# A change to a kernel

A Trainium2 kernel in raw Bass. Each change is traced through the code before it is run; then its result is given, and at the end why.

## The inputs

From the reference program:

~~~python
D_MODEL = 1024
BATCH = 1
SEQ = 256
DEPTH = 2
CHUNK = 64
N_A_LAYERS = DEPTH // 2
N_B_LAYERS = DEPTH - N_A_LAYERS
RWKV_HEAD = 64
RWKV_HEADS = D_MODEL // RWKV_HEAD
DECAY_LORA = 64
A_LORA = 64
GATE_LORA = 160
LNX_EPS = 64e-5
DA_HEAD_DIM = 64
DA_HEADS = D_MODEL // (2 * DA_HEAD_DIM)
DA_V_DIM = 2 * DA_HEAD_DIM
ROPE_DIM = DA_HEAD_DIM // 4
ROPE_THETA = 500000.0
Q_BLOCK = 128
SUBLN_EPS = 1e-5
D_FF = ((8 * D_MODEL + 3 * 256 - 1) // (3 * 256)) * 256
NORM_EPS = 1e-6
DEPTH_2 = 1
GRID_W = 64
CTX_LEN = 256
HG_DIM = 128
HG_WIDTH = D_MODEL // 2
HG_HEADS = HG_WIDTH // HG_DIM
MLP_WIDTH = D_MODEL - HG_WIDTH
MLP_HEADS = 4
MLP_DIM = MLP_WIDTH // MLP_HEADS
MLP_CHUNK = 128
SCAN_CHUNK = 32
MIX_WIDTH = HG_WIDTH + MLP_WIDTH
PROJ_WIDTH = 5 * HG_WIDTH + 2 * MLP_WIDTH
D_FF_2 = 2816
CONV_W = 3
EPS = 1e-6
_drawn_inputs = setup_inputs
def setup_inputs(seed=0):
    out = dict(first_inputs(seed))
    for name, value in second_inputs(seed + 1).items():
        if name != "x":
            out[name + "_2"] = value
    return out
def setup_inputs(seed=0):
    import zlib
    import numpy as np
    out = dict(_drawn_inputs(seed))
    spreads = {}
    factors = {'rw_w1': 3.411,
     'rw_w2': 3.428,
     'rw_lnx_w': 4.044,
     'kv_g': 3.62,
     'k_norm_g': 5.536,
     'da_q_norm_g': 5.339,
     'da_lam_q2': 3.422,
     'da_subln_g': 5.789,
     'ctx_2': 8.0,
     'c_ctx_2': 8.0,
     'b_ada_2': 3.47,
     'norm_mix_2': 2.689,
     'norm_ffn_2': 2.844,
     'hg_norm_2': 6.037,
     'sgu_norm_g_2': 4.995,
     'sgu_norm_b_2': 8.0,
     'b_spatial_2': 5.621,
     'conv_b_2': 8.0}
    for name, (base, spread) in spreads.items():
        noise = np.random.default_rng([zlib.crc32(name.encode()), seed]).standard_normal(out[name].shape)
        drawn = base * np.exp(spread * noise) if base else spread * noise
        out[name] = __import__('jax').numpy.asarray(drawn.astype(out[name].dtype))
    for name, factor in factors.items():
        out[name] = (out[name] * factor).astype(out[name].dtype)
    return out
~~~

## The kernel

This version passes the check below. Parts that the changes do not touch are left out, as marked.

~~~python
import concourse.bass as bass
from concourse import mybir
from contextlib import ExitStack
import math
import numpy as np
F32 = mybir.dt.float32
F32R = mybir.dt.float32r
I32 = mybir.dt.int32
ALU = mybir.AluOpType
ACT = mybir.ActivationFunctionType
AXX = mybir.AxisListType.X
P = 128
D = 1024
KT = D // P
S = 256
TT = S // P
CH = 64
FF = 2816
FT = FF // P
# ... lines 20 to 34 left out
NBANK = 8
# ... lines 36 to 78 left out
def stream():
    out = []
    def wide(stage, n, name=None, first=0):
        out.extend((stage, i, half, "wide", W_AT[name or stage][0] + first + i) for i in range(n) for half in range(2))
    def ffn(n):
        for c in range(PAIR_N):
            out.extend((f"gu{n}", c, half, "wide", W_AT[f"gu{n}"][0] + c) for half in range(2))
            if c >= LAG:
                out.append((f"dn{n}", c - LAG, 0, "down", PAIR_N * n + c - LAG))
        out.extend((f"dn{n}", c, 0, "down", PAIR_N * n + c) for c in range(PAIR_N - LAG, PAIR_N))
    wide("k", 2)
    wide("lora1", 1)
    for stage, i, half in (("v", 0, 0), ("v", 0, 1), ("r", 0, 0), ("v", 1, 0), ("v", 1, 1), ("r", 0, 1), ("r", 1, 0), ("r", 1, 1)):
# ... lines 92 to 113 left out
    if stage in ("v", "av", "ctx") or (stage == "in" and i in IN_TOKENS):
        return KT // 2, 512
    return KT, S
def build(nc, wide, down, x_t, ctx_t, cols, cons, rows, w_sp, out):
    with ExitStack() as ctx:
        place_of = {}
        sbuf_at = [(nc.sbuf_base + 63) // 64 * 64]
        def sb(name, shape, dt=F32):
            place_of[name] = sbuf_at[0]
            sbuf_at[0] += (math.prod(shape[1:]) * 4 + 63) // 64 * 64
            return nc.alloc_sbuf_tensor_at(name, shape, dt, offset=place_of[name])
# ... lines 125 to 127 left out
        def sem(name):
            if name not in sems:
                sems[name] = ctx.enter_context(nc.semaphore(name))
            return sems[name]
        ring = sb("ring", [P, RING, HALF])
        high = sb("high", [P, HIGHS, HALF], F32R)
        resid = sb("resid", [P, KT, S])
        col = sb("col", [P, NCOL])
# ... lines 136 to 141 stand in the diff
        part = [rounded(f"part{i}", f"buf{i}", [P, KT, S]) for i in range(12)]
        banks = [ctx.enter_context(nc.psum_tensor(f"bank{i}", [P, 512], F32)) for i in range(NBANK)]
        def pcol(name, i=0, n=1):
            return col[:, COL_AT[name][0] + i:COL_AT[name][0] + i + n]
# ... lines 146 to 149 left out
        def piece(t, j):
            return flat(t)[:, 512 * j:512 * (j + 1)]
# ... lines 152 to 155 left out
        ident = const("ident")
        jobs = {}
        uses = [0] * NBANK
        turn = {}
        def place_at(key, b):
            jobs[key] = (b, uses[b])
            uses[b] += 1
        def place(key, among=tuple(range(NBANK))):
            turn[among] = turn.get(among, -1) + 1
            place_at(key, among[turn[among] % len(among)])
# ... lines 166 to 170 left out
        def unit_job(stage, i, half, key):
            unit_end[UNIT_NO[(stage, i, half)]] = key
        def plan_proj(name):
            for c in range(2):
                for j in range(2):
                    place((name, 2 * c + j))
                    unit_job(name, c, j, (name, 2 * c + j))
        def plan_tokens(stage, c, keys, among=tuple(range(NBANK))):
# ... lines 179 to 204 left out
        for cb in range(KT):
# ... lines 206 to 242 left out
        place_at(("yc", 3), 4)
        place_at(("yvar", 3), 5)
# ... lines 245 to 258 stand in the diff
                place((n, j), among)
        plan_tokens("av", 1, [("av", 2), ("av", 3)], (2, 3))
# ... lines 261 to 278 left out
                for j in range(3):
                    place(("aosum", j), HEAD_BANKS)
# ... lines 281 to 287 stand in the diff
        def plan_in(d, half):
            if d in IN_TOKENS:
# ... lines 290 to 329 left out
        free = [sem(f"bank_free{b}") for b in range(NBANK)]
        slot_full = [sem(f"slot_full{r}") for r in range(RING)]
        def bank_of(key):
            return banks[jobs[key][0]]
        def wait_full(eng, key):
            b, use = jobs[key]
            eng.wait_ge(full[b], use + 1)
        def wait_freed(eng, key):
            b, use = jobs[key]
            eng.wait_ge(free[b], use + 1)
# ... lines 340 to 353 left out
            def go(self, ins):
                self.n += 1
                ins.then_inc(self.sem, 1)
# ... lines 357 to 361 left out
        def spread(ap, shape):
            return ap.unsqueeze(1).to_broadcast(shape)
# ... lines 364 to 374 left out
        def value_of(name):
            return buf[LOW_BUF[name]]
        def low_of(name):
            return part[LOW_BUF[name]]
        def high_of(name):
            return part[HIGH_BUF[name]]
        def part_value(name, j):
            return 4 * SPLITS.index(name) + j + 1
# ... lines 383 to 397 left out
        NORM_SQ = [buf[4], buf[9], buf[9], buf[9], buf[10], buf[9], buf[10], buf[9]]
        ak_t, aq_t, ao_t = buf[4], buf[6], buf[9]
        k_sq, q_sq, ao_sq = buf[7], buf[9], buf[3]
        av_tok = buf[5][:, :, :].rearrange("p (t a) b -> p t (a b)", t=TT)
        turn_t = buf[8]
        prob = buf[7][:, :, :].rearrange("p (w i q) n -> p w i (q n)", w=2, i=2)
        Q_COLS = [slice(0, P), slice(P, 3 * P)]
        prob_t = buf[8][:, :, :].rearrange("p (w a) n -> p w (a n)", w=2)
        def act_value(f):
            return buf[2][:, f % ACTS, :]
        def act_low(f):
            return part[2][:, f % ACTS, :]
        def act_high(f):
            return part[5][:, f % ACTS, :]
        def wait_act_slot(eng, n, f):
            if f >= ACTS:
# ... lines 414 to 419 stand in the diff
        f_c = work[:, 0, :, :].rearrange("p (d t) n -> p d t n", d=2)
        v_c = work[:, 1, 0:2, :]
        k_c = buf[10][:, :, :].rearrange("p (d t a) n -> p d t (a n)", d=2, t=TT)
# ... lines 423 to 436 left out
        gain = tiny[:, 112:136]
# ... lines 438 to 441 left out
        sums = tiny[:, 176:184].rearrange("p (w n) -> p w n", w=2)
        lam_t = tiny[:, 184:186]
        neg_lam = tiny[:, 186:187]
# ... lines 445 to 450 stand in the diff
        HG_SCALE = float(P) ** -0.5
        def ada_w(c, half):
            return flat(buf[(9 if c < ADA_BOTH else 3) + half]).rearrange("p (e n) -> p e n", n=D)
        silu_row = flat(buf[7]).rearrange("p (c n) -> p c n", c=2)
        def load_c(eng, n):
            at = ROW_AT["c"][0]
            eng.dma_start(silu_row[:, 0:n, :].rearrange("p c n -> p (c n)"), rows[0:1, at:at + n * D].partition_broadcast(P)).then_inc(sem("c_in"), 16)
        def load_x(eng, j):
            eng.dma_start(resid[:, 2 * j:2 * j + 2, :], x_t[:, 2 * j:2 * j + 2, :]).then_inc(sem(f"x_in{j}"), 16)
        with nc.Block() as block:
            @block.sync
            def _(sp):
# ... lines 463 to 468 left out
                for u, (stage, i, half, which, at) in enumerate(UNITS):
# ... lines 470 to 476 left out
                    if which == "down":
                        src = down[at].rearrange("p (k n) -> p k n", n=n)
                    elif n == S:
                        src = wide[at].rearrange("p (k n) -> p k n", k=KT)[:, :, n * half:n * (half + 1)]
                    else:
                        src = wide[at][:, k * n * half:k * n * (half + 1)].rearrange("p (k n) -> p k n", n=n)
                    sp.dma_start(unit_views(u)[0], src).then_inc(slot_full[u % RING], 16)
                for t in range(KT):
                    sp.wait_ge(sem("out_ready"), t + 1)
                    sp.dma_start(out[:, t, :], resid[:, t, :]).then_inc(sem("out_done"), 16)
                sp.wait_ge(sem("out_done"), 16 * KT)
            @block.tensor
            def _(pe):
                mm = nc.tensor.matmul
                def open_bank(key):
                    b, use = jobs[key]
                    if use > 0:
                        pe.wait_ge(free[b], use)
                    return banks[b]
                def close(ins, key):
                    ins.then_inc(full[jobs[key][0]], 1)
                def arrived(stage, i, half):
                    u = UNIT_NO[(stage, i, half)]
                    pe.wait_ge(sem("unit_low"), u + 1)
                    if stage in SHARED:
                        pe.wait_ge(sem("unit_low_rest"), FT * SHARED.index(stage) + 2 * i + half + 1)
# ... lines 503 to 510 left out
                def wait_part(name, kt):
                    pe.wait_ge(sem("part_low"), part_value(name, kt // 2))
                def norm(n):
                    bank = open_bank(("norm", n))
                    for kt in range(KT):
                        if kt % 2 == 0:
                            pe.wait_ge(sem("norm_sq"), 4 * n + kt // 2 + 1)
                        last = mm(bank[:, 0:S], const("ones"), NORM_SQ[n][:, kt, :], start=kt == 0, stop=kt == KT - 1)
                    close(last, ("norm", n))
# ... lines 520 to 525 left out
                def unit_columns(bank, w, x, first):
# ... lines 527 to 529 left out
                    for kt in range(KT):
                        wait_part(x, kt)
                        for half in range(2):
# ... lines 533 to 544 stand in the diff
                        if not half:
                            for t in range(TT):
                                open_bank(keys[t])
# ... lines 548 to 563 left out
                def gate_up(n, c):
                    for i in range(2):
                        w = arrived(f"gu{n}", c, i)
# ... lines 567 to 572 stand in the diff
                    mm(bank, wh, act_high(f), start=f == 0 and cb % 2 == 0, stop=False, skip_group_check=True)
                    mm(bank, wh, act_low(f), start=False, stop=False, skip_group_check=True)
                    return mm(bank, wl, act_high(f), start=False, stop=f == FT - 1, skip_group_check=True)
                def down_pair(n, c):
# ... lines 577 to 580 left out
                    for f in (2 * c, 2 * c + 1):
                        pe.wait_ge(sem("act_ready"), FT * n + f + 1)
# ... lines 583 to 585 left out
                def feed_forward(n, after_gate=lambda c: None, after_first=lambda: None):
# ... lines 587 to 592 left out
                    for cb in range(KT):
                        if cb == 1:
                            after_first()
                        for f in range(FT - 2 * LAG, FT):
                            if cb == 0:
                                pe.wait_ge(sem("act_ready"), FT * n + f + 1)
# ... lines 599 to 609 left out
                for i, (c0, m, src) in enumerate([(0, 64, 1), (64, 64, 2), (128, 128, 3), (256, 32, 3)]):
                    bank = open_bank(("l1", i))
                    for kt in range(KT):
                        pe.wait_ge(sem("mix_in"), 4 * (src - 1) + kt // 2 + 1)
# ... lines 614 to 690 left out
                for p, pair in enumerate(PAIRS):
# ... lines 692 to 755 left out
                    for what in ("q0", "sa0", "st", "q1", "sa1", "yt"):
                        for g in pair:
# ... lines 758 to 791 left out
                            else:
                                for hd in range(2):
                                    o = hd * CH
                                    for c in range(2):
                                        dst = bank[o:o + CH, c * P:(c + 1) * P]
# ... lines 797 to 809 left out
                for i in (1, 2):
                    o_tiles(i, range(0, 6))
# ... lines 812 to 827 stand in the diff
                tokens("av", 1, [("av", 2), ("av", 3)], "hkv", False)
                def scores_of(h):
# ... lines 830 to 847 left out
                def context(pieces):
                    for d, half, t in pieces:
# ... lines 850 to 852 left out
                        for k in range(KT // 2):
                            kt = KT // 2 * half + k
                            wait_part("hc", kt)
                            last = split_mm(bank[:, :], tile_of("hc", kt, slice(t * P, (t + 1) * P)), [z[:, k, :] for z in w], kt == 0, kt == KT - 1)
# ... lines 857 to 867 left out
                for i in range(4):
                    wait_freed(pe, ("av", i))
# ... lines 870 to 880 left out
                            sum_heads(j)
# ... lines 882 to 888 stand in the diff
                        for d in range(2):
# ... lines 890 to 973 left out
                for j in range(2):
                    bank = open_bank(("go", j))
                    for i in range(2):
                        h = 2 * j + i
                        dst = bank[:, i * S:(i + 1) * S]
# ... lines 979 to 998 left out
            def _(eng):
# ... lines 1000 to 1004 left out
                def release(ins, key):
                    ins.then_inc(free[jobs[key][0]], 1)
                def split_to(n):
                    while done[0] < min(n, len(UNITS)):
                        u = done[0]
                        done[0] += 1
                        if UNITS[u][0] == "lora1":
                            eng.wait_ge(sem("unit_high"), u)
                            eng.sem_inc(sem("unit_high"), 1)
# ... lines 1014 to 1018 left out
                        act_(hi, raw, ACT.Copy).then_inc(sem("unit_high"), 1)
                def ahead(stage, i, half):
                    split_to(UNIT_NO[(stage, i, half)] + HIGHS + 1)
                def part_of(name, j):
                    eng.wait_ge(sem("part_raw"), part_value(name, j))
                    act_(piece(high_of(name), j), piece(value_of(name), j), ACT.Copy).then_inc(sem("part_high"), 1)
                def parts(name):
                    for j in range(4):
# ... lines 1027 to 1037 stand in the diff
                    root(n)
                def proj_out(name, dst):
                    for j in range(4):
# ... lines 1041 to 1051 stand in the diff
                    for key, dst in jobs_out:
                        wait_full(eng, key)
                        release(act_(dst, bank_of(key)[:, :], ACT.Ln, scale=1.0 / n, bias=eps), key)
                    for key, dst in jobs_out:
# ... lines 1056 to 1083 stand in the diff
                for j in (0, 1):
                    load_x(eng, j)
# ... lines 1086 to 1121 left out
                def key_square(p):
                    eng.wait_ge(sem("kk_ready"), p + 1)
                    act_(piece(b_t, p), piece(kk_t, p), ACT.Square).then_inc(sem("kk_sq"), 1)
# ... lines 1125 to 1167 left out
                for p, pair in enumerate(PAIRS):
# ... lines 1169 to 1207 left out
                    for what in ("q0", "sa0", "q1", "sa1", "yt"):
                        for g in pair:
                            key = (what, g)
                            wait_full(eng, key)
                            if what == "yt":
                                dst, src = y_t[:, g, :], bank_of(key)[:, 0:S]
                            else:
                                i = {"q0": 0, "sa0": 1, "q1": 3}.get(what)
                                dst = work[:, g % 2, 3, 0:P] if i is None else work[:, g % 2, 0, i * P:(i + 1) * P]
                                src = bank_of(key)[:, 0:P]
# ... lines 1218 to 1230 left out
                y_square(3)
                part_of("y", 2)
# ... lines 1233 to 1248 stand in the diff
                def silu_of(n):
                    eng.wait_ge(sem("c_in"), 16 * (3 - n))
                    act_(silu_row[:, 0:n, :], silu_row[:, 0:n, :], ACT.Silu).then_inc(sem("silu_c"), 1)
                def context_norm(c):
                    if c == 0:
                        silu_of(2)
                    if c == 9:
                        eng.wait_ge(sem("ctx_in"), 16)
                        eng.wait_ge(sem("ada_done"), 2 * ADA_BOTH)
                        for j in range(4):
# ... lines 1259 to 1283 stand in the diff
                    wait_freed(eng, ("ao", 2 * j))
                    wait_freed(eng, ("ao", 2 * j + 1))
                    act_(piece(ao_sq, j), piece(ao_t, j), ACT.Square).then_inc(sem("ao_sq"), 1)
# ... lines 1287 to 1291 left out
                def exps(h):
# ... lines 1293 to 1295 left out
                    for i in range(2):
                        key = ("s", h, i)
                        for qt in range(2):
                            n = 2 * qt + i
                            ins = act_(prob[:, h % 2, i, Q_COLS[qt]], bank_of(key)[:, Q_COLS[qt]], ACT.Exp, scale=ISS,
                                       bias=mx[:, h % 2, n:n + 1], accum_out=sums[:, h % 2, n:n + 1])
# ... lines 1302 to 1324 left out
                part_of("ao", 1)
                part_of("ao", 2)
# ... lines 1327 to 1334 stand in the diff
                    if c == 0:
                        silu_of(1)
                    if c == 1:
# ... lines 1338 to 1340 left out
                        act_(ck, cf, ACT.Sigmoid, scale=-1.0).then_inc(sem("gate_k"), 1)
                        eng.wait_ge(sem("gate_abs"), 1)
                        own.step(act_(c_log, c_log, ACT.Exp, scale=-1.0))
                        act_(c_log, c_log, ACT.Ln, bias=one_col).then_inc(sem("gate_log1p"), 1)
# ... lines 1345 to 1410 left out
                    act_(gate_tmp(f), gate_tmp(f), ACT.Gelu).then_inc(sem("gate"), 1)
                for f in range(FT):
# ... lines 1413 to 1419 left out
                    act_(gate_tmp(f), bank_of(key)[:, S:2 * S], ACT.Identity, scale=pcol("conv_w", 9 * f + TAPS.index((1, 1))),
                         bias=pcol("conv_b", f)).then_inc(sem("tap_in"), 1)
# ... lines 1422 to 1485 left out
            def _(eng):
# ... lines 1487 to 1489 left out
                def release(ins, key):
                    ins.then_inc(free[jobs[key][0]], 1)
                def split_to(n):
                    while done[0] < min(n, len(UNITS)):
                        u = done[0]
                        done[0] += 1
                        if UNITS[u][0] == "lora1":
                            eng.wait_ge(sem("unit_low"), u)
                            eng.sem_inc(sem("unit_low"), 1)
# ... lines 1499 to 1503 left out
                        v.tensor_tensor(low, raw, hi.bitcast(F32), ALU.subtract).then_inc(sem("unit_low"), 1)
                def ahead(stage, i, half):
                    split_to(UNIT_NO[(stage, i, half)] + HIGHS + 1)
                def low_piece(name, j):
                    eng.wait_ge(sem("part_high"), part_value(name, j))
                    v.tensor_tensor(piece(low_of(name), j), piece(value_of(name), j), piece(high_of(name), j).bitcast(F32), ALU.subtract).then_inc(sem("part_low"), 1)
# ... lines 1510 to 1512 left out
                def emit(ins, kt):
                    if kt % 2:
                        ins.then_inc(sem("part_raw"), 1)
                    else:
# ... lines 1517 to 1543 stand in the diff
                    for c in range(PAIR_N - LAG, PAIR_N):
                        ahead(f"dn{n}", c, 0)
                def plain_add(cb, bank):
                    return v.tensor_tensor(resid[:, cb, :], resid[:, cb, :], bank, ALU.add)
                def gated(n, f, cols):
                    key = ("gu", n, f)
# ... lines 1550 to 1564 stand in the diff
                sq = NORM_SQ[0]
                eng.wait_ge(sem("norm_sq"), 2)
                own.go(v.tensor_tensor(piece(sq, 0), piece(sq, 0), piece(sq, 1), ALU.add))
# ... lines 1568 to 1570 left out
                v.tensor_tensor(sq[:, 0, :], sq[:, 0, :], sq[:, 1, :], ALU.add).then_inc(sem("x_squares"), 1)
# ... lines 1572 to 1575 left out
                def shifted(j):
                    two = slice(2 * j, 2 * j + 2)
# ... lines 1578 to 1621 left out
                eng.wait_ge(sem("part_raw"), part_value("mix4", 3))
# ... lines 1623 to 1627 left out
                def keys_raw(p):
                    for kt in of_pair(p):
                        ins = v.tensor_scalar(kk_t[:, kt, :], k_t[:, kt, :], pcol("k_k", kt), None, ALU.mult)
# ... lines 1631 to 1644 left out
                def decay_ends(p):
                    own.settle()
                    two = slice(2 * p, 2 * p + 2)
# ... lines 1648 to 1695 left out
                    v.tensor_tensor(piece(y_t, j), piece(y_t, j), piece(g_t, j), ALU.mult).then_inc(sem("part_raw"), 1)
# ... lines 1697 to 1720 left out
                for p, pair in enumerate(PAIRS):
# ... lines 1722 to 1789 left out
                    elif p == 3:
# ... lines 1791 to 1794 left out
                        low_piece("y", 1)
                        gate_out(3)
# ... lines 1797 to 1803 stand in the diff
                    eng.wait_ge(sem("silu_c"), 1 if c < ADA_BOTH else 2)
                    for e in range(2):
# ... lines 1806 to 1809 left out
                    eng.sem_inc(sem("ada_done"), 1)
                def modulation_out(c, n):
                    at = 4 * c
                    m = 2 if c < ADA_BOTH else 1
                    own.step(v.tensor_tensor(ada[:, at:at + 4 * n, 0:m], ada[:, at:at + 4 * n, 0:m],
                                             pcol("b_ada", at, 4 * n).unsqueeze(2).to_broadcast([P, 4 * n, m]), ALU.add))
# ... lines 1816 to 1825 stand in the diff
                        own.settle()
                        for kt in (2 * j, 2 * j + 1):
                            emit(v.tensor_scalar(value_of(name)[:, kt, :], value_of(name)[:, kt, :], ada[:, 8 * part + kt, which:which + 1], None,
                                                 ALU.add), kt)
                    low_piece(name, 3)
# ... lines 1831 to 1853 stand in the diff
                    eng.wait_ge(sem("head_root"), 4 * i + 4)
                    v.scalar_tensor_tensor(flat(z), flat(z), pcol(("k_norm", "q_norm")[i]), flat(rs), ALU.mult, ALU.mult)\
# ... lines 1856 to 1862 left out
                def rope_keys():
# ... lines 1864 to 1868 left out
                    v.tensor_tensor(flat(ak_t), flat(ak_t), flat(turn_t), ALU.add).then_inc(sem("roped"), 1)
                    eng.wait_ge(sem("roped"), 1)
                def rope_queries(j):
# ... lines 1872 to 1875 left out
                    v.tensor_tensor(piece(aq_t, j), piece(aq_t, j), piece(turn_t, j), ALU.add).then_inc(sem("roped"), 1)
# ... lines 1877 to 1940 left out
                low_piece("ao", 1)
                low_piece("ao", 2)
# ... lines 1943 to 1949 stand in the diff
                        modulation(f - 2 + 2 * ADA_BOTH)
# ... lines 1951 to 1956 left out
                    if c == 2:
                        eng.wait_ge(sem("gate_log1p"), 1)
                        eng.wait_ge(sem("gate_k"), 1)
                        v.scalar_tensor_tensor(cf, cf, 0.0, c_log, ALU.min, ALU.subtract).then_inc(sem("ctx_log"), 1)
                    if c == 6:
                        for d in range(2):
# ... lines 1963 to 1969 stand in the diff
                down_resid(1, plain_add)
                norm_root(5)
                modulated(resid, "hx", 0, 0, 0)
# ... lines 1973 to 1975 left out
                for d in (1, 2):
# ... lines 1977 to 1981 left out
                    ins = v.scalar_tensor_tensor(reach_q[:, four, :], q_x, HG_SCALE, f_x[:, four, :], ALU.mult, ALU.mult)
                    own.go(ins) if d == 1 else ins.then_inc(sem("reach_ready"), 1)
                    if d == 1:
                        ahead("in", d, 1)
                v.tensor_tensor(k_sum, reach_k[:, 0:4, :], reach_k[:, 4:8, :], ALU.add).then_inc(sem("diag_ready"), 1)
# ... lines 1987 to 2042 left out
                def spatial_out():
                    for j in range(2):
                        key = ("z", j)
                        wait_full(eng, key)
                        for i in range(2):
                            h = 2 * j + i
                            dst = mix_t[:, h, :].rearrange("p (t n) -> p t n", t=TT)
                            ins = v.tensor_tensor(dst, bank_of(key)[:, i * S:(i + 1) * S].rearrange("p (t n) -> p t n", t=TT),
# ... lines 2051 to 2055 left out
                        v.tensor_tensor(piece(mix_t, j), piece(mix_t, j), piece(u_x, j), ALU.mult).then_inc(sem("part_raw"), 1)
# ... lines 2057 to 2092 left out
                    v.tensor_tensor(piece(mix_t, 2 + j), piece(o_t, j), piece(gate_x, j), ALU.mult).then_inc(sem("part_raw"), 1)
# ... lines 2094 to 2217 left out
~~~

## The check

Each version is built for the chip and then run in the instruction-level simulator with its race detector on. The run must end, and the outputs must be finite and agree with the reference within bounds. A version can fail by a data race, a semaphore race, a deadlock, NaN or inf, wrong values, a read of memory that it has not written, or a refusal by the build. The simulator fills memory that was never written with NaN and refuses most reads of bytes that still belong to an earlier tile.

## Change 1, to the kernel above

~~~diff
--- before.py
+++ after.py
@@ -136,6 +136,7 @@
         con = sb("con", [P, NCON])
         buf = [sb(f"buf{i}", [P, KT, S]) for i in range(12)]
         rstd = sb("rstd", [P, S])
+        rstd_c = sb("rstd_c", [P, S])
         tiny = sb("tiny", [P, 640])
         work = sb("work", [P, 2, 4, 512])
         ring_r = rounded("ring_r", "ring", [P, RING, HALF])
@@ -245,14 +246,19 @@
         for i in range(4):
             place_at(("o", i), (6, 7, 0, 1)[i])
             unit_job("o", i // 2, i % 2, ("o", i))
-        place(("norm", 1))
+        place_at(("norm", 1), 0)
         plan_ffn(0, lambda c: [("norm", 2)] if c == 10 else ())
+        place(("ak", 0))
         place(("norm", 3))
-        plan_proj("ak")
+        for i in range(1, 4):
+            place(("ak", i))
+        for i in range(4):
+            unit_job("ak", i // 2, i % 2, ("ak", i))
         plan_proj("aq")
         for n in ("aksum", "aqsum"):
             for j in range(4):
                 place((n, j))
+        place(("root_turned", 0))
         plan_tokens("av", 0, [("av", 0), ("av", 1)])
         for n, among in (("akrot", (0, 1, 2, 3)), ("aqrot", (6, 7, 4, 5))):
             for j in range(4):
@@ -281,7 +287,7 @@
         plan_ctx(CTX_PIECES[CTX_TAKEN[HEADS]:])
         place(("aosum", 3), VALUE_BANKS)
         plan_proj("awo")
-        place(("norm", 4))
+        place_at(("norm", 4), 0)
         plan_ffn(1, lambda c: [("csum", d, t) for d in range(2) for t in range(TT)] if c == 4 else
                  [("cstate", d) for d in range(2)] if c == 7 else ())
         place(("norm", 5))
@@ -414,6 +420,9 @@
                 wait_unit(eng, UNIT_NO[(f"dn{n}", (f - ACTS) // 2, 0)])
         def gate_tmp(f):
             return buf[8][:, f % 4, :]
+        def scaled(f):
+            return buf[8][:, 2 * (f % 4):2 * (f % 4) + 2, :]
+        GAINS = {"ffn0": "g_ffn0", "hkv": "kv_g", "hq": "g_mix1", "ffn1": "g_ffn1"}
         def grid(f):
             return buf[8][:, 4 + 2 * (f % 2):6 + 2 * (f % 2), :].rearrange("p a b -> p (a b)")[:, 0:6 * 66].rearrange("p (r c) -> p r c", c=66)
         ctx_r = buf[11]
@@ -445,6 +454,7 @@
         sub_col = tiny[:, 187:188]
         one_col, eps_norm, eps_lnx, eps_sub = (tiny[:, i:i + 1] for i in (188, 189, 190, 191))
         bn = tiny[:, 192:192 + 8 * 6].rearrange("p (a s) -> p a s", a=8)
+        root_tok = tiny[:, 104:106]
         bna = tiny[:, 240:256].rearrange("p (a s) -> p a s", a=8)
         lam_tmp = tiny[:, 256:384].rearrange("p (a n) -> p a n", a=2)
         ISS = CH ** -0.5
@@ -533,12 +543,14 @@
                             last = split_mm(bank[:, half * S:(half + 1) * S], [z[:, kt, half * P:(half + 1) * P] for z in w], tile_of(x, kt),
                                             kt + half == 0, kt == KT - 1, shared=True)
                     return last
-                def project(name, x):
+                def project(name, x, after_first=lambda: None):
                     for c in range(2):
                         for j in range(2):
                             w = arrived(name, c, j)
                             bank = open_bank((name, 2 * c + j))
                             close(unit_columns(bank, w, x, c + j == 0), (name, 2 * c + j))
+                            if c + j == 0:
+                                after_first()
                 def tokens(stage, i, keys, x, first, which=(0, 1)):
                     for half in which:
                         w = arrived(stage, i, half)
@@ -567,6 +579,8 @@
                         key = ("gu", n, 2 * c + i)
                         bank = open_bank(key)
                         close(unit_columns(bank, w, f"ffn{n}", c + i == 0), key)
+                        if c + i == 0 and n < 2:
+                            norm((1, 4)[n])
                 def down_tile(n, f, cb, w):
                     bank = banks[jobs[("dn", n, cb // 2)][0]][:, cb % 2 * S:(cb % 2 + 1) * S]
                     wl, wh = (z[:, f % 2, cb * P:(cb + 1) * P] for z in w)
@@ -812,16 +826,19 @@
                 for i in range(3):
                     o_tiles(i, range(6, KT))
                 o_tiles(3, range(0, KT))
-                norm(1)
                 def context_sums(c):
                     if c == 10:
                         norm(2)
                 feed_forward(0, context_sums)
-                norm(3)
-                project("ak", "hkv")
+                project("ak", "hkv", lambda: norm(3))
                 project("aq", "hq")
                 for i, name in enumerate(("aksum", "aqsum")):
                     sums_over(name, const("head_sum"), (k_sq, q_sq)[i], lambda j: pe.wait_ge(sem("head_sq"), 4 * i + j + 1))
+                bank = open_bank(("root_turned", 0))
+                pe.wait_ge(sem("norm_root"), 4)
+                for t in range(TT):
+                    last = nc.tensor.transpose(bank[:, t * P:(t + 1) * P], rstd[:, t * P:(t + 1) * P], ident)
+                close(last, ("root_turned", 0))
                 tokens("av", 0, [("av", 0), ("av", 1)], "hkv", False)
                 for i, name in enumerate(("akrot", "aqrot")):
                     sums_over(name, const("rope_swap"), (ak_t, aq_t)[i], lambda j: pe.wait_ge(sem("head_normed"), i + 1))
@@ -882,7 +899,6 @@
                 context(CTX_PIECES[CTX_TAKEN[HEADS]:])
                 sum_heads(3)
                 project("awo", "ao")
-                norm(4)
                 def context_states(c):
                     if c == 4:
                         pe.wait_ge(sem("ctx_log"), 1)
@@ -1027,11 +1043,15 @@
                         part_of(name, j)
                 def square(n, src, j):
                     act_(piece(NORM_SQ[n], j), piece(src, j), ACT.Square).then_inc(sem("norm_sq"), 1)
-                def root(n):
+                def root(n, dst=rstd):
                     wait_full(eng, ("norm", n))
-                    act_(rstd[:, :], bank_of(("norm", n))[:, 0:S], ACT.Ln, scale=1.0 / D, bias=eps_norm).then_inc(free[jobs[("norm", n)][0]], 1)
+                    act_(dst[:, :], bank_of(("norm", n))[:, 0:S], ACT.Ln, scale=1.0 / D, bias=eps_norm).then_inc(free[jobs[("norm", n)][0]], 1)
                     wait_freed(eng, ("norm", n))
-                    act_(rstd[:, :], rstd[:, :], ACT.Exp, scale=-0.5).then_inc(sem("norm_root"), 1)
+                    act_(dst[:, :], dst[:, :], ACT.Exp, scale=-0.5).then_inc(sem("norm_root"), 1)
+                def gained_high(name, j):
+                    for kt in (2 * j, 2 * j + 1):
+                        ins = act_(high_of(name)[:, kt, :], resid[:, kt, :], ACT.Identity, scale=pcol(GAINS[name], kt))
+                        ins.then_inc(sem("part_high"), 1) if kt % 2 else own.go(ins)
                 def norm(n, src):
                     for j in range(4):
                         square(n, src, j)
@@ -1041,11 +1061,15 @@
                         wait_full(eng, (name, j))
                         release(act_(piece(dst, j), bank_of((name, j))[:, :], ACT.Copy), (name, j))
                         ahead(name, j // 2, j % 2)
-                def tokens_out(stage, c, keys, dst):
+                def tokens_out(stage, c, keys, dst, scale=lambda t: 1.0):
                     ahead(stage, c, 0)
                     for t in range(TT):
                         wait_full(eng, keys[t])
-                        release(act_(dst(t), bank_of(keys[t])[:, :], ACT.Copy), keys[t])
+                        if stage == "av":
+                            ins = act_(dst(t), bank_of(keys[t])[:, :], ACT.Identity, scale=scale(t))
+                        else:
+                            ins = act_(dst(t), bank_of(keys[t])[:, :], ACT.Copy)
+                        release(ins, keys[t])
                     ahead(stage, c, 1)
                 def rsqrt_of(jobs_out, n, eps, signal):
                     log_table()
@@ -1056,28 +1080,36 @@
                         wait_freed(eng, key)
                         act_(dst, dst, ACT.Exp, scale=-0.5).then_inc(sem(signal), 1)
                 def gate_high(n, f):
-                    wait_freed(eng, ("gu", n, f))
+                    if n < 2:
+                        eng.wait_ge(sem("act_raw"), FT * n + f + 1)
+                    else:
+                        wait_freed(eng, ("gu", n, f))
                     wait_act_slot(eng, n, f)
                     act_(act_high(f), act_value(f), ACT.Copy).then_inc(sem("act_high"), 1)
                 def ffn(n, between=lambda c: None):
                     for f in range(FT):
-                        key = ("gu", n, f)
-                        wait_full(eng, key)
-                        if f >= 4:
-                            wait_freed(eng, ("gu", n, f - 4))
-                        act_(gate_tmp(f), bank_of(key)[:, 0:S], ACT.Silu).then_inc(sem("gate"), 1)
+                        if f == 0:
+                            root((1, 4)[n])
+                        wait_freed(eng, ("gu", n, f))
+                        gate = scaled(f)[:, 0, :]
+                        act_(gate, gate, ACT.Silu).then_inc(sem("gate"), 1)
                         ahead(f"gu{n}", f // 2, f % 2)
-                        gate_high(n, f)
+                        if f:
+                            gate_high(n, f - 1)
                         if f % 2:
                             between(f // 2)
                             if f // 2 >= LAG:
                                 ahead(f"dn{n}", f // 2 - LAG, 0)
+                    gate_high(n, FT - 1)
                 def down(n, norm_no):
                     log_table()
                     for j in range(KT // 2):
                         wait_freed(eng, ("dn", n, j))
+                        if n == 0:
+                            gained_high("hkv", j)
                         square(norm_no, resid, j)
-                    root(norm_no)
+                    if n:
+                        root(norm_no)
                     for c in range(PAIR_N - LAG, PAIR_N):
                         ahead(f"dn{n}", c, 0)
                 log_table()
@@ -1233,16 +1265,18 @@
                 y_log(3)
                 y_root(3)
                 part_of("y", 3)
-                def project_resid(name, norm_no):
+                def project_resid(name, norm_no, into=None):
                     log_table()
                     for j in range(4):
                         wait_freed(eng, (name, j))
+                        if into:
+                            gained_high(into, j)
                         square(norm_no, resid, j)
                         if j < 3:
                             ahead(name, j // 2, j % 2)
-                    root(norm_no)
-                project_resid("o", 1)
-                parts("ffn0")
+                    if not into:
+                        root(norm_no)
+                project_resid("o", 1, "ffn0")
                 ahead("o", 1, 1)
                 eng.dma_start(ctx_r[:, :, :], ctx_t).then_inc(sem("ctx_in"), 16)
                 load_c(eng, 2)
@@ -1259,25 +1293,26 @@
                             square(2, ctx_r, j)
                     if c == 10:
                         log_table()
-                        root(2)
+                        root(2, rstd_c)
                 ffn(0, context_norm)
                 parts("hc")
                 down(0, 3)
-                parts("hkv")
-                parts("hq")
+                for j in range(4):
+                    gained_high("hq", j)
+                root(3)
                 for name, dst, sq in (("ak", ak_t, k_sq), ("aq", aq_t, q_sq)):
-                    for j in range(5):
-                        if j < 4:
-                            wait_full(eng, (name, j))
-                            release(act_(piece(dst, j), bank_of((name, j))[:, :], ACT.Copy), (name, j))
-                            ahead(name, j // 2, j % 2)
-                        if j:
-                            wait_freed(eng, (name, j - 1))
-                            act_(piece(sq, j - 1), piece(dst, j - 1), ACT.Square).then_inc(sem("head_sq"), 1)
+                    for j in range(4):
+                        wait_freed(eng, (name, j))
+                        ahead(name, j // 2, j % 2)
+                        act_(piece(sq, j), piece(dst, j), ACT.Square).then_inc(sem("head_sq"), 1)
                 rsqrt_of([((name, j), piece(sq, j)) for name, sq in (("aksum", k_sq), ("aqsum", q_sq)) for j in range(4)],
                          CH, eps_norm, "head_root")
+                wait_full(eng, ("root_turned", 0))
+                release(act_(root_tok.unsqueeze(2), bank_of(("root_turned", 0))[:, 0:S].rearrange("p (t n) -> p t n", t=TT)[:, :, 0:1], ACT.Copy), ("root_turned", 0))
+                wait_freed(eng, ("root_turned", 0))
                 for c in range(2):
-                    tokens_out("av", c, [("av", 2 * c), ("av", 2 * c + 1)], lambda t: av_tok[:, t, 512 * c:512 * (c + 1)])
+                    tokens_out("av", c, [("av", 2 * c), ("av", 2 * c + 1)], lambda t: av_tok[:, t, 512 * c:512 * (c + 1)],
+                               lambda t: root_tok[:, t:t + 1])
                 eng.wait_ge(sem("lam_in"), 1)
                 act_(lam_t, lam_t, ACT.Exp).then_inc(sem("lam_exp"), 1)
                 def square_heads(j):
@@ -1327,8 +1362,7 @@
                 context_out(CTX_PIECES[CTX_TAKEN[HEADS]:])
                 root_heads([3])
                 part_of("ao", 3)
-                project_resid("awo", 4)
-                parts("ffn1")
+                project_resid("awo", 4, "ffn1")
                 ahead("awo", 1, 1)
                 load_c(eng, 1)
                 def context_gates(c):
@@ -1517,27 +1551,34 @@
                         own.go(ins)
                 def norm_root(n):
                     eng.wait_ge(sem("norm_root"), n + 1)
-                def norm_apply(src, name, gain_col):
-                    for kt in range(KT):
-                        emit(v.scalar_tensor_tensor(value_of(name)[:, kt, :], src[:, kt, :], gain_col(kt), rstd[:, :], ALU.mult, ALU.mult), kt)
-                        if kt % 2 and kt >= 3:
-                            low_piece(name, kt // 2 - 1)
-                    low_piece(name, 3)
-                def add_resid(name):
+                def gained_low(name, j):
+                    eng.sem_inc(sem("part_raw"), 1)
+                    eng.wait_ge(sem("part_high"), part_value(name, j))
+                    for kt in (2 * j, 2 * j + 1):
+                        ins = v.scalar_tensor_tensor(low_of(name)[:, kt, :], resid[:, kt, :], pcol(GAINS[name], kt), high_of(name)[:, kt, :].bitcast(F32),
+                                                     ALU.mult, ALU.subtract)
+                        ins.then_inc(sem("part_low"), 1) if kt % 2 else own.go(ins)
+                def add_resid(name, into):
                     for j in range(4):
                         key = (name, j)
                         wait_full(eng, key)
                         release(v.tensor_tensor(piece(resid, j), piece(resid, j), bank_of(key)[:, :], ALU.add), key)
+                        if j in (1, 2):
+                            gained_low(into, j - 1)
                         if j < 3:
                             ahead(name, j // 2, j % 2)
+                    gained_low(into, 2)
+                    gained_low(into, 3)
                     for j in range(4):
                         wait_freed(eng, (name, j))
-                def down_resid(n, add):
+                def down_resid(n, add, after=lambda j: None):
                     for cb in range(KT):
                         key = ("dn", n, cb // 2)
                         wait_full(eng, key)
                         ins = add(cb, bank_of(key)[:, cb % 2 * S:(cb % 2 + 1) * S])
                         release(ins, key) if cb % 2 else own.go(ins)
+                        if cb % 2:
+                            after(cb // 2)
                     for j in range(KT // 2):
                         wait_freed(eng, ("dn", n, j))
                 def down_ahead(n):
@@ -1550,15 +1591,25 @@
                     eng.wait_ge(sem("gate"), FT * n + f + 1)
                     wait_act_slot(eng, n, f)
                     release(v.tensor_tensor(act_value(f), gate_tmp(f), bank_of(key)[:, cols], ALU.mult), key)
-                def ffn(n, gname, between=lambda c: None):
+                def scale_both(n, f):
+                    key = ("gu", n, f)
+                    wait_full(eng, key)
+                    release(v.tensor_tensor(scaled(f), bank_of(key)[:, :].rearrange("p (a n) -> p a n", a=2), spread(rstd[:, :], [P, 2, S]), ALU.mult), key)
+                def gated_scaled(n, f):
+                    eng.wait_ge(sem("gate"), FT * n + f + 1)
+                    wait_act_slot(eng, n, f)
+                    v.tensor_tensor(act_value(f), scaled(f)[:, 0, :], scaled(f)[:, 1, :], ALU.mult).then_inc(sem("act_raw"), 1)
+                def ffn(n, between=lambda c: None):
                     norm_root((1, 4)[n])
-                    norm_apply(resid, f"ffn{n}", lambda kt: pcol(gname, kt))
                     for f in range(FT):
+                        scale_both(n, f)
+                        if f >= 1:
+                            gated_scaled(n, f - 1)
                         ahead(f"gu{n}", f // 2, f % 2)
-                        gated(n, f, slice(S, 2 * S))
                         between(f)
                         if f % 2 and f // 2 >= LAG:
                             ahead(f"dn{n}", f // 2 - LAG, 0)
+                    gated_scaled(n, FT - 1)
                 for ap, value in ((one_col, 1.0), (eps_lnx, LNX_EPS), (eps_sub, SUBLN_EPS)):
                     own.go(v.memset(ap, value))
                 v.memset(eps_norm, NORM_EPS).then_inc(sem("eps_ready"), 1)
@@ -1797,7 +1848,7 @@
                         low_piece("y", 2)
                 y_out(3)
                 low_piece("y", 3)
-                add_resid("o")
+                add_resid("o", "ffn0")
                 def modulation(n):
                     c, half = n // 2, n % 2
                     eng.wait_ge(sem(f"ada_in{half}"), 16 * (c + 1))
@@ -1816,10 +1867,10 @@
                 def gain_of(i, which, part, g):
                     own.step(v.scalar_tensor_tensor(gain[:, 8 * i:8 * i + 8].unsqueeze(2), ada[:, 8 * part:8 * part + 8, which:which + 1], 1.0,
                                                     pcol(g, 0, 8).unsqueeze(2), ALU.add, ALU.mult))
-                def modulated(src, name, i, which, part):
+                def modulated(src, name, i, which, part, root=rstd):
                     for j in range(4):
                         for kt in (2 * j, 2 * j + 1):
-                            own.go(v.scalar_tensor_tensor(value_of(name)[:, kt, :], src[:, kt, :], gain[:, 8 * i + kt:8 * i + kt + 1], rstd[:, :],
+                            own.go(v.scalar_tensor_tensor(value_of(name)[:, kt, :], src[:, kt, :], gain[:, 8 * i + kt:8 * i + kt + 1], root[:, :],
                                                           ALU.mult, ALU.mult))
                         if j:
                             low_piece(name, j - 1)
@@ -1831,23 +1882,27 @@
                 def side0(f):
                     if f % 2 == 0 and 0 <= f // 2 - 1 < 2 * ADA_BOTH:
                         modulation(f // 2 - 1)
-                ffn(0, "g_ffn0", side0)
+                ffn(0, side0)
                 modulation_out(0, ADA_BOTH)
                 gain_of(2, 1, 1, "norm_mix")
                 norm_root(2)
-                modulated(ctx_r, "hc", 2, 1, 0)
-                down_resid(0, plain_add)
-                norm_root(3)
-                norm_apply(resid, "hkv", lambda kt: pcol("kv_g", kt))
+                modulated(ctx_r, "hc", 2, 1, 0, rstd_c)
+                down_resid(0, plain_add, lambda j: gained_low("hkv", j - 1) if j else None)
+                gained_low("hkv", 3)
                 down_ahead(0)
-                norm_apply(resid, "hq", lambda kt: pcol("g_mix1", kt))
+                for j in range(4):
+                    gained_low("hq", j)
                 eng.wait_ge(sem("lam_rows_in"), 16)
                 lam4 = prow("lam").rearrange("p (a b n) -> p a b n", a=2, b=2)
                 own.step(v.tensor_tensor(lam_tmp, lam4[:, :, 0, :], lam4[:, :, 1, :], ALU.mult))
                 v.tensor_reduce(lam_t, lam_tmp, AXX, ALU.add).then_inc(sem("lam_in"), 1)
                 own.go(v.tensor_scalar(sub_col, pcol("subln"), 1.0 - LAM_INIT, None, ALU.mult))
-                for name in ("ak", "aq"):
+                norm_root(3)
+                for name, dst in (("ak", ak_t), ("aq", aq_t)):
                     for j in range(4):
+                        wait_full(eng, (name, j))
+                        two = dst[:, 2 * j:2 * j + 2, :]
+                        release(v.tensor_tensor(two, bank_of((name, j))[:, :].rearrange("p (a n) -> p a n", a=2), spread(rstd[:, :], [P, 2, S]), ALU.mult), (name, j))
                         ahead(name, j // 2, j % 2)
                 def head_norm(i):
                     z, rs = (ak_t, aq_t)[i], (k_sq, q_sq)[i]
@@ -1943,7 +1998,7 @@
                 scale_heads(3)
                 ahead("ctx", 2, 1)
                 low_piece("ao", 3)
-                add_resid("awo")
+                add_resid("awo", "ffn1")
                 def side1(f):
                     c = f // 2 if f % 2 else -1
                     if 0 <= f - 2 < 2 * (ADA_ALL - ADA_BOTH):
@@ -1963,7 +2018,7 @@
                             for t in range(TT):
                                 wait_freed(eng, ("csum", d, t))
                         v.tensor_tensor(ck, ck, cf, ALU.mult).then_inc(sem("ctx_k"), 1)
-                ffn(1, "g_ffn1", side1)
+                ffn(1, side1)
                 modulation_out(ADA_BOTH, ADA_ALL - ADA_BOTH)
                 gain_of(0, 0, 1, "norm_mix")
                 gain_of(1, 0, 4, "norm_ffn")
~~~

### Trace

1. Hunks in order.
 - `rstd_c` is a new [P, S] SBUF tensor.
 - Bank plan: `norm 1` and `norm 4` are pinned to bank 0. `norm 3` moves after `ak 0`. `root_turned` goes between `aqsum` and `av`.
 - Names: `scaled(f)` covers all eight rows of buf[8], `GAINS` is added, and `root_tok` is tiny[:, 104:106].
 - PE: `norm(1)` and `norm(4)` run after the first gu unit, `norm(3)` after `ak 0`. Two transposes of `rstd` are added.
 - ACT: `root` takes a target, `gained_high` is new, `tokens_out` scales av. The feed-forward silu works in place. `ak`/`aq` are no longer drained here.
 - DVE: `gained_low`, `scale_both`, `gated_scaled` and semaphore `act_raw` are new. The `ak`/`aq` drain moves here. `modulated` takes a root.

2. Arithmetic. Before, x·g·r entered each matmul; now x·g does, and r multiplies the output. r depends on the token alone, so it commutes with the contraction. The gate becomes silu(r·g)·(r·u), since `scale_both` scales both halves of the bank before the silu. `ak` and `aq` are scaled by the same `rstd` of norm 3. `av` has tokens on partitions, so it needs r per partition. The ones matmul makes `rstd` equal on every partition, and the transpose puts token t·128+p on partition p; column 0 of each block goes to `root_tok[:, t]`. The values agree.

3. Bank order. The PE runs `ak 0`, norm 3, `ak 1`..`3`, `aq`, eight sums, `root_turned`, then av; the plan places them in that order. With eight banks rotating, `root_turned` is the ninth job from `aksum 0` and shares its bank. ACT's Ln pass releases that before waiting for `root_turned`, so no cycle arises. Norm 1 is planned before gu 0 but opened after it. That would stall only if gu 0 also took bank 0. The placements inside `plan_ffn` are left out, so this stays open for norm 1 and norm 4.

4. Does the late norm 1 deadlock on weight units? gu0 unit 0 must be split before DVE passes `norm_root(1)`. DVE last calls `ahead("o", 1, 0)`, which splits through that unit's number plus HIGHS. If gu0 directly follows the o units, its first unit is two later, so HIGHS of 2 or more suffices. Both values are in left-out lines. ACT passes `ahead("o", 1, 1)` before `root(1)`. For `ak 0`, both engines run ahead over the final dn units before they wait for norm 3, which closes that instance.

5. Counters of `part_*`. At ffn0 j=0, ACT waits for the release of o 0, then writes both high rows and increments `part_high`. DVE increments `part_raw` with `sem_inc`, waits for `part_high`, and increments `part_low` on the odd row. DVE issues lows 0 and 1 after adds 1 and 2, then 2 and 3 after the loop: four increments, as before. An outstanding `part_raw` increment from y is settled, since `low_piece("y", 3)` waits for the high that depended on it. hc, hkv and hq follow in that order on both engines. The even row's `own.go` followed by the odd row's signal is the shape `emit` has.

6. Is `resid` read too early by `gained_low` on its own engine? The Trainium skill's Vector engine page warns that DRAIN does not protect a same-engine read after write. Here the add's release lets ACT pass `wait_freed`, ACT raises `part_high`, and DVE waits for that. A semaphore chain therefore carries the dependency. hkv and hq use the same chain.

7. Feed-forward by hand.
 - f=0: DVE scales into rows 0-1 and releases. ACT does `root(1)`, waits freed 0, applies silu, and sets `gate` to 1.
 - f=1: DVE scales into rows 2-3, then `gated_scaled(0)` waits for gate 1 and increments `act_raw` to 1. ACT's `gate_high(0)` waits for exactly 1.
 - f=4: `scale_both` rewrites rows 0-1. Their readers were silu 0 and `gated_scaled(0)`; both are proven by the gate waits, the second because ACT waits for its `act_raw` in `gate_high(0)` before silu 2, whose `gate` DVE waits for in trip 3. The same-engine read of row 1 in `gated_scaled` is ordered through release, silu and gate.
 - f=21: the tail calls finish f=21, so `act_raw` reaches 22, and 44 after ffn1.

 DVE does `gated_scaled(f-1)` before its `ahead`, while ACT does its `ahead` before `gate_high(f-1)`; neither waits on the other's later work.

8. Side work. ACT at c=1 is f=3, and DVE's wait for `gate_log1p` is at f=5. DVE at f=13 waits for the csum releases, after the products through f=12 are issued. ACT at c=9 waits for `ada_done`; DVE needs gates through f-1 to get there. The one-trip delay loosens these edges.

9. Lifetimes of `rstd`. `root(2, rstd_c)` and `modulated(..., rstd_c)` keep norm 2's root out of `rstd`. Root 3 follows all dn releases, which follow the last scaling. Root 4 follows the ACT wait on `root_turned` and much later work. The PE waits `norm_root` at 4 before transposing.

10. Earlier writes of high halves. `gained_high("ffn0", 0)` can now run while the o 3 matmuls still read the y parts, and hkv's first piece while later dn columns read buf[2] and buf[5]. Does either buffer coincide? hkv cannot be in buf[5], because `av_tok` fills it while hkv is still needed; buf[2] is not excluded. The LOW_BUF and HIGH_BUF tables are left out. hq is safe: its highs follow every dn release. It also cannot sit in buf[9] against the moved norm 3, since `q_sq` fills buf[9] while aq still reads hq.

11. Moved reads of squares. Norm 1 reads buf[9] later than before, and the ada DMA into it is in left-out lines. Norm 4 reads buf[10], while ACT first writes `ck` at c=1, after `root(4)` saw norm 4 full. The ctx_r and c loads follow `wait_freed` of o 3, so all o matmuls are over.

12. Legality. `scale_both` and the ak drain take one PSUM and one SBUF operand. Identity with a [P, 1] scale already has a counterpart in the tap code. Transposes are fp32 into PSUM. `root_tok` is written by an ACT Copy and waited through `wait_freed` before use. Whether tiny 104:106 is otherwise free is not printed; one extra KiB is small.

13. Weighing. No printed line shows a fault. The riskiest new access is the early high write beside running matmuls (step 10), which only hidden tables could condemn, then bank 0 for norms 1 and 4. The in-place gate reuse, the riskiest printed access, is closed by `eng.wait_ge(sem("gate"), FT * n + f + 1)`. The forecast is a pass.

Verdict before the run: it passes the check (chance of passing: 72 in 100).

### Result

The version passed the check. It also gave the right result on a Trainium2 chip.

## Why change 1 passed

A near version deadlocked:

~~~text
DeadlockException: Deadlock detected!
simulate(): machine quiescent with 14 timeline(s) still parked — deadlock:
  Core 0: DVE waits for ACT, ACT waits for DVE.
  Core 0: DVE is stuck at I-12627 (TensorTensor, kernel.py:1536): unit_high (Sem163) is 27 and must be >= 28. ACT I-10377 (Activation, kernel.py:1035) would add 1, but comes 2 instructions after I-10374, where ACT is stuck; 129 more instructions would add to it.
  Core 0: ACT is stuck at I-10374 (Activation, kernel.py:1088): act_raw (Sem178) is 5 and must be >= 6. DVE I-12631 (TensorTensor, ker
~~~

From that version to this one:

~~~diff
--- before.py
+++ after.py
@@ -1095,9 +1095,11 @@
                         act_(gate, gate, ACT.Silu).then_inc(sem("gate"), 1)
                         ahead(f"gu{n}", f // 2, f % 2)
-                        gate_high(n, f)
+                        if f:
+                            gate_high(n, f - 1)
                         if f % 2:
                             between(f // 2)
                             if f // 2 >= LAG:
                                 ahead(f"dn{n}", f // 2 - LAG, 0)
+                    gate_high(n, FT - 1)
                 def down(n, norm_no):
                     log_table()
~~~

The near version broke on a cycle between ACT and DVE in the new feed-forward. DVE puts `gated_scaled(n, f - 1)` in trip f, after `scale_both(n, f)`, so the product for f=5 is issued only in trip 6. Before that, in trip 5, DVE runs `ahead(f"dn{n}", f // 2 - LAG, 0)`, whose splits need `unit_high` from ACT.

The near version called `gate_high(n, f)` in the same trip. Its ACT stood at `eng.wait_ge(sem("act_raw"), FT * n + f + 1)` in trip 5: the message has `act_raw` at 5, wanting 6. Its own down-unit split, which raises `unit_high`, came after that wait. DVE stood at `unit_high` 27, wanting 28, ahead of the product, likely I-12631; the message is cut there. The message says each engine waits for the other. Trip 5 suggests LAG is 2, whose line is left out.

Here `gate_high(n, f - 1)` under `if f:` waits in trip 5 for 5 only, which DVE has issued at the head of its trip 5. ACT then splits the down unit, DVE goes on to trip 6, and the closing `gate_high(n, FT - 1)` takes f=21. The rule, from the code: an engine must not wait on a product issued after work that needs that engine's later increments.

The trace in hindsight. The forecast was right. Step 7 decided it: it ran the one-trip delay and showed that `gate_high(f-1)` waits on a product already issued. It compared this only with the gate-up `ahead`. The down-unit `ahead`, where the near version stopped, was not traced in the loop, so the closest risk was only partly closed. The closing sentence of step 8 is too broad: at the csum wait in trip 13 DVE has now issued the products through f=12, where before it had issued those through f=13, but the `gate_high` ahead of ACT's csum releases in trip 9 now takes f=8, where before it took f=9, so that edge is unchanged, not looser. Steps 3, 4, 10, 11 and 12 left doubts on unprinted lines: the bank of gu 0, HIGHS, the buffer tables, the ada load and the use of `tiny`. The simulator pass shows that none of them produced a fault the check finds; the chip run gave the right result.

To carry over. When a product is moved one loop trip later on one engine, check every wait for it on the other engine against the prefetch splits between them, including those that run only on some trips.
